# A change to a kernel

A Trainium2 kernel in raw Bass. Each change is traced through the code before it is run; then its result is given, and at the end why.

## The inputs

From the reference program:

~~~python
D_MODEL = 1024
BATCH = 1
SEQ = 1024
DEPTH = 1
HEAD_A = 64
N_HEADS_A = 8
C_A = N_HEADS_A * HEAD_A
R_DECAY = 64
R_ICLR = 64
R_VRES = 32
GN_EPS = HEAD_A * 1e-5
C_B = 512
CONV_W = 3
C_C = 512
POOL_WINDOWS = (2, 4, 8, 16)
N_POOL_GROUPS = 4
G_C = C_C // N_POOL_GROUPS
N_BRANCH = 3
BRANCH_W = 512
NORM_EPS = 1e-6
N_RWKV_IN = 4 * C_A + R_DECAY + R_ICLR
N_CONV_IN = 4 * C_B
N_POOL_IN = 2 * C_C
N_GATE_IN = N_BRANCH * D_MODEL
N_IN = N_RWKV_IN + N_CONV_IN + N_POOL_IN + N_GATE_IN
HEAD_DIM = 64
ATTN_HEADS = 8
ATTN_KV_HEADS = 2
ATTN_GROUP = ATTN_HEADS // ATTN_KV_HEADS
RET_HEADS = 8
ATTN_WIDTH = ATTN_HEADS * HEAD_DIM
KV_WIDTH = ATTN_KV_HEADS * HEAD_DIM
RET_WIDTH = RET_HEADS * HEAD_DIM
MIX_WIDTH = ATTN_WIDTH + RET_WIDTH
IN_PROJ = ATTN_WIDTH + 2 * KV_WIDTH + 4 * RET_WIDTH
WINDOW = 128
BLOCK = 128
RET_CHUNK = 128
ROPE_THETA = 10000.0
D_FF = -(-8 * D_MODEL // (3 * 256)) * 256
EPS = 1e-6
NEG_INF = -1e30
_drawn_inputs = setup_inputs
def setup_inputs(seed=0):
    out = dict(first_inputs(seed))
    for name, value in second_inputs(seed + 1).items():
        if name != "x":
            out[name + "_2"] = value
    return out
def setup_inputs(seed=0):
    import zlib
    import numpy as np
    out = dict(_drawn_inputs(seed))
    spreads = {}
    factors = {'rwkv_w_up': 8.0,
     'rwkv_a0': 3.438,
     'rwkv_gn_b': 6.503,
     'attn_norm_w_2': 4.329,
     'q_norm_w_2': 8.0,
     'k_norm_w_2': 8.0,
     'attn_sink_2': 8.0,
     'ret_norm_w_2': 8.0,
     'ffn_norm_w_2': 5.326}
    for name, (base, spread) in spreads.items():
        noise = np.random.default_rng([zlib.crc32(name.encode()), seed]).standard_normal(out[name].shape)
        drawn = base * np.exp(spread * noise) if base else spread * noise
        out[name] = __import__('jax').numpy.asarray(drawn.astype(out[name].dtype))
    for name, factor in factors.items():
        out[name] = (out[name] * factor).astype(out[name].dtype)
    return out
~~~

## The kernel

This version passes the check below. Parts that the changes do not touch are left out, as marked.

~~~python
from contextlib import ExitStack
import numpy as np
import concourse.bass as bass
from concourse import mybir
F32 = mybir.dt.float32
F32R = mybir.dt.float32r
ALU = mybir.AluOpType
ACT = mybir.ActivationFunctionType
AX_X = mybir.AxisListType.X
P = 128
D = 1024
S = 1024
HS = 512
KT = D // P
HOP = 130.0
SLACK = 0.0
EPS = 1e-6
GN_EPS = 64 * 1e-5
T_R, T_K, T_V, T_Z, T_WA = 0, 4, 8, 12, 16
T_CB, T_CC, T_CU, T_CZ = 17, 21, 25, 29
T_PU, T_PZ, T_G = 33, 37, 41
NT_IN = 65
NT_IN2 = 22
NF = 22
V_PRE, V_POST, V_ATT, V_FFN, V_MU = 0, 8, 16, 24, 32
V_KK, V_KA, V_RK, V_A0, V_GW, V_GB = 49, 53, 57, 61, 65, 69
V_CONV, V_PS, V_RET, V_QN, V_KN = 73, 85, 89, 93, 94
V_IN = 95
V_KA2, V_KA1, V_A0H, V_PSH = 95, 99, 103, 107
V_RETH = 111
V_ALL = 116
C_ID, C_TRI, C_MASK, C_BO, C_HS, C_ONE, C_INV, C_PW = 0, 128, 258, 386, 514, 516, 518, 582
C_ALL = 590
def constants():
    c = np.zeros((P, C_ALL), np.float32)
    c[:, C_ID:C_ID + P] = np.eye(P)
    s = np.arange(P)
    tri = np.zeros((P, 2, 65), np.float32)
    for q in range(2):
        for e in range(65):
            tri[(s // 64 == q) & (s % 64 < e), q, e] = -0.5 * np.exp(-0.5)
    c[:, C_TRI:C_TRI + 130] = tri.reshape(P, 130)
    t = np.arange(64)
    m = np.zeros((2, 64, 2, 64), np.float32)
    m[:, :, 0, :] = (t[:, None] < t[None, :])[None]
    m[:, :, 1, :] = (t[:, None] <= t[None, :])[None]
    c[:, C_MASK:C_MASK + P] = m.reshape(P, P)
    c[:, C_BO:C_BO + P] = (s[:, None] // 64 == s[None, :] // 64)
    c[:, C_HS:C_HS + 2] = (s[:, None] // 64 == np.arange(2)[None, :])
    c[:, C_ONE:C_ONE + 2] = 1.0
    for i in range(4):
        c[:, C_INV + 16 * i:C_INV + 16 * (i + 1)] = 1.0 / np.minimum(np.arange(16) + 1, 2 << i)
    c[:, C_PW:C_PW + 8] = -0.5
    return c
def cols(ap):
    return int(np.prod(ap.shape[1:]))
def in_psum(*aps):
    return any("PSUM" in str(x.space).upper() for x in aps if hasattr(x, "space"))
def tensor_tensor(out, in0, in1, op):
    return lambda e: e.tensor_tensor(out, in0, in1, op), (68 + 1.04 * cols(out), 148 + (165 if op == ALU.pow else 2.12) * cols(out))
def tensor_scalar(out, in0, s1, s2, op0, op1=None):
    if op1 is None:
        return lambda e: e.tensor_scalar(out, in0, s1, s2, op0), (68 + 1.04 * cols(out), 60 + 1.05 * cols(out))
    return lambda e: e.tensor_scalar(out, in0, s1, s2, op0, op1), (68 + 1.04 * cols(out), 60 + 1.05 * cols(out))
def scalar_tensor_tensor(out, in0, scalar, in1, op0, op1):
    return (lambda e: e.scalar_tensor_tensor(out=out, in0=in0, scalar=scalar, in1=in1, op0=op0, op1=op1),
            (128 + 1.04 * cols(out), 0))
def tensor_tensor_reduce(out, *args):
    return lambda e: e.tensor_tensor_reduce(out, *args), (78 + 1.04 * cols(out), 0)
def tensor_reduce(out, in_, axis, op):
    return lambda e: e.tensor_reduce(out, in_, axis, op), (68 + 1.04 * cols(in_), 0)
def tensor_copy(out, in_):
    return lambda e: e.tensor_copy(out, in_), (68 + 0.52 * cols(out), 60 + 3.4 * cols(out))
def reciprocal(out, in_):
    return lambda e: e.reciprocal(out, in_), (68 + 6.3 * cols(out), 0)
def memset(out, value):
    return lambda e: e.memset(out, value), (68 + 0.52 * cols(out), 60 + cols(out))
def activation(out, in_, func, **kw):
    return lambda e: e.activation(out, in_, func, **kw), (120 + 0.84 * cols(out), 0)
def matmul(out, lhsT, rhs, **kw):
    if lhsT.dtype == F32R:
        t = max(0.417 * cols(rhs), 59 if cols(lhsT) <= 64 else 107)
    else:
        t = max(1.667 * cols(rhs), 107 if cols(lhsT) <= 64 else 214)
    return lambda e: e.matmul(out, lhsT, rhs, **kw), (t + 3, 0)
def transpose(out, in_, ident=None):
    if ident is None:
        return lambda e: e.transpose(out, in_), (68 + 1.04 * cols(out), 0)
    return lambda e: e.transpose(out, in_, ident), (109, 0)
def dma_start(out, in_):
    return lambda e: e.dma_start(out, in_), (500, 0)
class Lane:
    def __init__(self, sem, used, times, head, which=0):
        self.sem = sem
        self.used = used
        self.times = times
        self.head = head or self
        self.which = which
        self.count = 0
        self.code = []
        self.passed = {}
        self.clock = 0.0
    def due(self, tokens):
        t = 0.0
        for x in tokens:
            if x is None:
                continue
            if isinstance(x, list):
                t = max(t, self.due(x))
            else:
                t = max(t, self.times[id(x[0]), x[1]])
        return t
    def wait(self, *tokens):
        for t in tokens:
            if t is None:
                continue
            if isinstance(t, list):
                self.wait(*t)
                continue
            sem, value = t
            if self.passed.get(id(sem), 0) < value:
                self.passed[id(sem)] = value
                self.code.append((None, sem, value))
    def spend(self, op, tokens):
        self.clock = max(self.clock, self.due(tokens) + HOP) + op[1][self.which]
    def do(self, op, *tokens):
        self.wait(*tokens)
        self.spend(op, tokens)
        self.count += 1
        self.code.append((op[0], self.sem, 1))
        self.times[id(self.sem), self.count] = self.clock
        return (self.sem, self.count)
    def quiet(self, op, *tokens):
        self.wait(*tokens)
        self.spend(op, tokens)
        self.code.append((op[0], None, 0))
    def dma(self, slot, out, in_, *tokens):
        self.wait(*tokens)
        op = dma_start(out, in_)
        self.spend(op, tokens)
        self.used[id(slot)] = slot
        slot.n += 16
        self.code.append((op[0], slot.sem, 16))
        self.times[id(slot.sem), slot.n] = self.clock + 2000 + int(np.prod(out.shape)) * 4 / 200
        return (slot.sem, slot.n)
    def early(self, tokens):
        return self.due(tokens) + HOP > max(self.clock, self.head.clock) + SLACK
    def at(self, op, *tokens):
        while self.early(tokens):
            yield
        return self.do(op, *tokens)
    def dma_at(self, slot, out, in_, *tokens):
        while self.early(tokens):
            yield
        return self.dma(slot, out, in_, *tokens)
    def play(self, e):
        for fn, sem, value in self.code:
            if fn is None:
                e.wait_ge(sem, value)
            elif sem is None:
                fn(e)
            else:
                fn(e).then_inc(sem, value)
class Slot:
    def __init__(self, t, sem=None):
        self.t = t
        self.sem = sem
        self.n = 0
        self.home = None
        self.after = []
    def done(self, *tokens):
        self.after = list(tokens)
        if self.home is not None:
            self.home.free.append(self)
class Ring:
    def __init__(self, slots):
        self.free = []
        self.add(slots)
    def add(self, slots):
        for s in slots:
            s.home = self
            self.free.append(s)
    def take(self):
        while not self.free:
            yield
        return self.free.pop(0)
def pause(n):
    for _ in range(n):
        yield
def build(nc, io, scratch="Internal"):
    ctx = ExitStack()
    def sem(name):
        return ctx.enter_context(nc.semaphore(name))
    used = {}
    times = {}
    pe = Lane(sem("pe"), used, times, None)
    act = Lane(sem("act"), used, times, pe)
    dve = Lane(sem("dve"), used, times, pe)
    pool = Lane(sem("pool"), used, times, pe, 1)
    sp = Lane(sem("sp"), used, times, pe)
    for x in (pe, act, dve, pool):
        times[id(x.sem), 0] = 0.0
    mem = {"at": 16512}
    def sb(name, shape, dt=F32):
        n = int(np.prod(shape[1:])) * 4
        t = nc.alloc_sbuf_tensor_at(name, list(shape), dt, offset=mem["at"])
        mem["at"] += (n + 31) // 32 * 32
        assert mem["at"] <= 229344, (name, mem["at"])
        return t
    def ring(name, n, shape, dt=F32, dma=False):
        return Ring([Slot(sb(f"{name}{i}", shape, dt), sem(f"{name}{i}s") if dma else None) for i in range(n)])
    def dram(name, shape):
        return nc.dram_tensor(name, shape, F32, kind=scratch).ap()
    banks = [ctx.enter_context(nc.psum_tensor(f"bank{i}", [P, 512], F32)) for i in range(8)]
    ps_main = Ring([Slot(b) for b in banks[0:2]])
    ps_side = Ring([Slot(b) for b in banks[2:5]])
    ps_z = [Slot(b) for b in banks[5:8]]
    def now():
        return [(x.sem, x.count) for x in (pe, act, dve, pool)]
    mixd = dram("mixd", [16, P, S])
    yd = dram("yd", [12, P, S])
    gd = dram("gd", [24, P, S])
    x1d = dram("x1d", [KT, P, S])
    md = dram("md", [KT, P, S])
    d1 = dram("d1", [8, 2, 16, 32, 32])
    d2 = dram("d2", [8, 2, 16, 32, 32])
    vec = sb("vec", [P, V_ALL])
    cst = sb("cst", [P, C_ALL])
    const_at = mem["at"]
    wup = sb("wup", [65, HS])
    aup = sb("aup", [P, HS])
    poolw = sb("poolw", [P, 4, P])
    xn = [[sb(f"xn{h}{x}", [P, KT, HS], F32R) for x in "hl"] for h in range(2)]
    phase_base = mem["at"]
    ident = cst[:, C_ID:C_ID + P]
    raw = ring("raw", 2, [P, 1024], dma=True)
    whl = Ring([Slot((sb(f"wh{i}", [P, 1024], F32R), sb(f"wl{i}", [P, 1024], F32R))) for i in range(2)])
    cslot = Slot(None, sem("cs"))
    units = {}
    def loader(plan, landed):
        for key, src in plan:
            r = yield from raw.take()
            landed[key] = (r, (yield from sp.dma_at(r, r.t[:, :], src, r.after)))
            yield
    def splitter(plan, landed):
        for key, src in plan:
            while key not in landed:
                yield
            w = yield from whl.take()
            r, tok = landed.pop(key)
            hi, lo = w.t
            a = yield from act.at(activation(hi[:, :], r.t[:, :], ACT.Copy), tok, w.after)
            b = (yield from pool.at(tensor_tensor(
                lo[:, :], r.t[:, :], hi[:, :].bitcast(F32), ALU.subtract), tok, a, w.after))
            r.done(a, b)
            units[key] = (w, [a, b])
            yield
    def weight(key):
        while key not in units:
            yield
        return units.pop(key)
    def gemm(bank, waits, terms):
        n = len(terms)
        out = bank
        for i, (ah, al, bh, bl, w) in enumerate(terms):
            pe.quiet(matmul(out, ah, bh, start=(i == 0), stop=False), waits if i == 0 else None, w)
            pe.quiet(matmul(out, ah, bl, start=False, stop=False))
            if i < n - 1:
                pe.quiet(matmul(out, al, bh, start=False, stop=False))
            else:
                tok = pe.do(matmul(out, al, bh, start=False, stop=True))
            yield
        return tok
    t_c = [sp.dma(cslot, vec[:, 0:V_IN], io["vec"])]
    t_x = []
    xs = sb("xs", [P, KT, S])
    xsl = [Slot(None, sem(f"xs{h}")) for h in range(2)]
    for h in range(2):
        for q in range(2):
            t = sp.dma(xsl[h], xs[:, 4 * q:4 * q + 4, HS * h:HS * h + HS],
                       io["x"][4 * q:4 * q + 4, :, HS * h:HS * h + HS].rearrange("k p s -> p k s"))
        t_x.append(t)
        if h == 0:
            t_c = sp.dma(cslot, cst[:, :], io["cst"])
            t_c = sp.dma(cslot, wup[:, :], io["wup"])
            t_c = sp.dma(cslot, aup[64:128, :], io["aup"])
            t_c = sp.dma(cslot, poolw[:, :, :], io["pool_w"].rearrange("g c d -> c g d"))
    sq = sb("sq", [P, KT, HS])
    acc = sb("acc", [P, HS])
    msq = sb("msq", [P, 4])
    rst = sb("rst", [P, 4])
    def rstd(acct, tk, msqt, rstt):
        b = yield from ps_side.take()
        for j in range(4):
            t = (yield from pe.at(matmul(b.t[:, j:j + 1], acct[:, P * j:P * j + P], cst[:, C_ONE:C_ONE + 1],
                             start=True, stop=True), tk, b.after, t_c))
        yield
        t = yield from dve.at(tensor_scalar(msqt[:, :], b.t[:, 0:4], 1.0 / D, EPS, ALU.mult, ALU.add), t)
        b.done(t)
        t = yield from pool.at(tensor_tensor(rstt[:, :], msqt[:, :], cst[:, C_PW:C_PW + 4], ALU.pow), t)
        yield
        b = yield from ps_side.take()
        for j in range(4):
            t = (yield from pe.at(matmul(b.t[:, P * j:P * j + P], rstt[:, j:j + 1].to_broadcast([P, P]), ident,
                             start=True, stop=True), t, b.after))
        yield
        return b, t
    def norm(h, src, t_src, w0, dst, buf, t_free):
        sqt, acct, msqt, rstt, nrm = buf
        tk = None
        for k in range(KT):
            a = yield from act.at(activation(sqt[:, k, :], src(k), ACT.Square), t_src(k), t_free)
            if k == 1:
                tk = yield from dve.at(tensor_tensor(acct[:, :], sqt[:, 0, :], sqt[:, 1, :], ALU.add), a, t_free)
            elif k > 1:
                tk = yield from dve.at(tensor_tensor(acct[:, :], acct[:, :], sqt[:, k, :], ALU.add), a, tk)
            yield
# ... lines 318 to 337 left out
    def drive(main):
        while True:
            queued = len(pe.code)
            try:
                next(main)
            except StopIteration:
                return
            for s in list(streams):
                try:
                    next(s)
                except StopIteration:
                    streams.remove(s)
            if len(pe.code) == queued:
                pe.clock += 100.0
    xtok = [None, None]
    def start():
        for h in range(2):
            xtok[h] = yield from norm(
                h, lambda k, h=h: xs[:, k, HS * h:HS * h + HS], lambda k, h=h: t_x[h], V_PRE, xn[h],
                (sq, acc, msq, rst, sq), [None] if h == 0 else [(pe.sem, pe.count), (act.sem, act.count), (pool.sem, pool.count)])
# ... lines 358 to 373 left out
        s.after = [pool.do(memset(s.t[:, 0:16], 0.0), t_start)] + t_start
# ... lines 375 to 378 left out
    def in_group(n, h, w, wt):
        b = yield from ps_main.take()
        hi, lo = w.t
        tok = yield from gemm(b.t[:, :], b.after, [
            (hi[:, P * k:P * k + P], lo[:, P * k:P * k + P], xn[h][0][:, k, :], xn[h][1][:, k, :],
             [wt, xtok[h][k]]) for k in range(KT)])
        return b, tok
    def store(slot, dst, src, *tokens):
        t = sp.dma(slot, dst, src, *tokens)
        slot.done(t)
        return t
# ... lines 390 to 450 left out
    def silu_tiles(n, w, wt, sz):
        for h in range(2):
            b, t = yield from in_group(n, h, w, wt)
            v = sz.t[:, 16 + HS * h:16 + HS * h + HS]
            ta = act.do(activation(v, b.t[:, :], ACT.Tanh, scale=0.5), t, sz.after)
            td = dve.do(scalar_tensor_tensor(out=v, in0=v, scalar=1.0, in1=b.t[:, :],
                                                                   op0=ALU.add, op1=ALU.mult), ta)
            b.done(td)
        w.done(t)
        return td
    def pool_tiles(i):
# ... lines 462 to 471 left out
        for m in range(i + 1):
# ... lines 473 to 477 left out
            yield
        o = s2 if a is s1 else s1
        iv = cst[:, C_INV + 16 * i:C_INV + 16 * i + 16]
        t1 = dve.do(tensor_tensor(o.t[:, 16:32], a.t[:, 16:32], iv, ALU.mult), tl, t_c, o.after)
# ... lines 482 to 502 left out
    def gate_tile(n, w, wt):
        g = yield from st.take()
        for h in range(2):
            b, t = yield from in_group(T_G + n, h, w, wt)
            ta = act.do(activation(g.t[:, 16 + HS * h:16 + HS * h + HS], b.t[:, :], ACT.Tanh, scale=0.5),
                        t, g.after)
            b.done(ta)
        w.done(t)
        tok_g[n] = store(g, gd[n], g.t[:, 16:16 + S], ta)
# ... lines 512 to 524 left out
    NSEG = 8
# ... lines 526 to 559 left out
    shared = {"chain": [None], "gn": [None], "prep": [None]}
    flags = {}
    def rwkv():
        t0 = [dve.do(memset(tw[64:65, :], 1.0), t_start),
# ... lines 564 to 571 left out
        for s in range(NSEG):
            yield from rwkv_prep(s)
            yield from rwkv_chain(s)
            if "gn" in flags:
                while not flags["gn"]:
                    yield
            flags["gn"] = False
            streams.append(rwkv_out(s))
        while not flags["gn"]:
            yield
        flags["rwkv"] = True
    def rwkv_prep(s):
        t0 = P * s
# ... lines 585 to 588 left out
        def seg(n, a, z):
            return mixd[n:n + 4, :, a:z].rearrange("i p s -> p i s")
# ... lines 591 to 636 left out
        t_e = tb
        ts = yield from dve.at(tensor_scalar(sc[0:64, :], b3.t[0:64, 0:16], 1e-24, None, ALU.max), ts, fr, shared["prep"])
        b3.done(ts)
        ts = yield from dve.at(reciprocal(sc[0:64, :], sc[0:64, :]), ts)
# ... lines 641 to 816 left out
    def rwkv_out(s):
# ... lines 818 to 857 left out
        ya.after = [td]
        tok_y[0] = td
        shared["gn"] = [t, t1, (pool.sem, pool.count)]
        flags["gn"] = True
    drive(phase1())
    mem["at"] = phase_base + 2 * 4096 + 2 * 8192
    done_rwkv = []
    def wait_rwkv():
        while "rwkv" not in flags:
            yield
    drive(wait_rwkv())
    t_p1 = now() + [tok_y[0]] + [x.after for x in st.free]
    ps_side.add(ps_z)
    for z in ps_z:
        z.after = z.after + t_p1[:4]
    def fresh(slot, tokens):
        slot.after = list(tokens)
        return slot
    yh = [sb(f"y{x}", [P, 12, HS], F32R) for x in "hl"]
# ... lines 877 to 884 left out
    outs = [sb("out0", [P, KT, HS])]
    xrs = [Slot(sb("xr0", [P, KT, HS]), sem("xr0s"))]
    assert mem["at"] == phase_base
    mem["at"] = phase_base + 2 * 4096 + 2 * 8192
    outs.append(sb("out1", [P, KT, HS]))
    xrs.append(Slot(sb("xr1", [P, KT, HS]), sem("xr1s")))
    mem["at"] = keep
    wb = {h: [(("br", h, u), io["w_br"][u]) for u in range(12)] for h in range(2)}
    wo = {h: [(("out", h, n), io["w_out"][n]) for n in range(8)] for h in range(2)}
    plan3 = wb[0] + wo[0] + wb[1] + wo[1]
    streams.append(loader(plan3, landed))
    streams.append(splitter(plan3, landed))
    tok_yh = {}
    tok_m = {}
    tok_out = {}
    tok_x1 = {}
    def y_load(h, free):
        for q in (4, 7, 10, 1):
            s = yield from gring.take()
            ids = [10, 11, 0] if q == 10 else [q, q + 1, q + 2]
            for j, i in enumerate(ids):
                t = yield from sp.dma_at(s, s.t[:, j, :], yd[i, :, HS * h:HS * h + HS], tok_y[i] if i > 3 else tok_y[0], s.after)
            yield
            for j, i in enumerate(ids):
                ta = yield from act.at(activation(yh[0][:, i, :], s.t[:, j, :], ACT.Copy), t, free)
                tb = yield from pool.at(tensor_tensor(yh[1][:, i, :], s.t[:, j, :], yh[0][:, i, :].bitcast(F32), ALU.subtract), ta, free)
                tok_yh[h, i] = [ta, tb]
                yield
            s.done(ta, tb)
    gates = {}
    def gate_load(h):
        gv = gd.rearrange("(b n) p s -> n p b s", b=3)
        for n in range(KT):
            s = yield from gring.take()
            gates[h, n] = (s, (yield from sp.dma_at(s, s.t[:, :, :], gv[n, :, :, HS * h:HS * h + HS], s.after,
                                     [tok_g[8 * b + n] for b in range(3)])))
            yield
    def half_streams(h, free):
        yield from y_load(h, free)
        yield from gate_load(h)
    def proj(h):
        held = {}
        idx = 0
        for n in range(KT):
            m = t = None
            for br in (1, 2, 0):
                terms = []
                for k in range(4):
                    u, o = divmod(idx, 8)
                    if u not in held:
                        held[u] = yield from weight(("br", h, u))
                    (wh, wl), wt = held[u][0].t, held[u][1]
                    yk = 4 * br + k
                    while (h, yk) not in tok_yh:
                        yield
                    terms.append((wh[:, P * o:P * o + P], wl[:, P * o:P * o + P], yh[0][:, yk, :], yh[1][:, yk, :],
                                  [wt, tok_yh[h, yk]]))
                    idx += 1
                b = yield from ps_main.take()
                tok = yield from gemm(b.t[:, :], b.after, terms)
                if idx % 8 == 0:
                    held.pop(idx // 8 - 1)[0].done(tok)
                while (h, n) not in gates:
                    yield
                g, tg = gates[h, n]
                p = yield from pring.take()
                td = dve.do(scalar_tensor_tensor(out=p.t[:, :], in0=g.t[:, br, :], scalar=1.0, in1=b.t[:, :],
                                                 op0=ALU.add, op1=ALU.mult), tok, tg, p.after)
                b.done(td)
                if m is None:
                    m, t = p, td
                else:
                    t = dve.do(tensor_tensor(m.t[:, :], m.t[:, :], p.t[:, :], ALU.add), td, t)
                    p.done(t)
            g.done(td)
            ta = act.do(activation(mh[0][:, n, :], m.t[:, :], ACT.Copy), t, shared.get("mfree"), t_p1)
            tb = dve.do(tensor_tensor(mh[1][:, n, :], m.t[:, :], mh[0][:, n, :].bitcast(F32), ALU.subtract), ta,
                        shared.get("mfree"), t_p1)
            m.done(ta, tb)
            tok_m[h, n] = [ta, tb]
        return tok
    def out_proj(h):
        for n in range(KT):
            w, wt = yield from weight(("out", h, n))
            hi, lo = w.t
            b = yield from ps_main.take()
            tok = yield from gemm(b.t[:, :], b.after, [
                (hi[:, P * k:P * k + P], lo[:, P * k:P * k + P], mh[0][:, k, :], mh[1][:, k, :], [wt, tok_m[h, k]])
                for k in range(KT)])
            w.done(tok)
            ta = act.do(activation(outs[h][:, n, :], b.t[:, :], ACT.Copy, scale=0.5), tok, shared["outfree"])
            b.done(ta)
            tok_out[h, n] = ta
        shared["mfree"] = tok
    def sum_squares(src, wait_src, tk_free):
        tk = prev = None
        for k in range(KT):
            w = yield from wait_src(k)
            p = yield from pring.take()
            ta = yield from act.at(activation(p.t[:, :], src(k), ACT.Square), w, p.after)
            if k == 0:
                prev = (p, ta)
            elif k == 1:
                tk = yield from dve.at(tensor_tensor(acc3[:, :], prev[0].t[:, :], p.t[:, :], ALU.add), ta, prev[1], tk_free)
                prev[0].done(tk)
                p.done(tk)
            else:
                tk = yield from dve.at(tensor_tensor(acc3[:, :], acc3[:, :], p.t[:, :], ALU.add), ta, tk)
                p.done(tk)
            yield
        return tk
    def post(h):
        out, xr = outs[h], xrs[h]
        tx = yield from sp.dma_at(xr, xr.t[:, :, :], io["x"][:, :, HS * h:HS * h + HS].rearrange("k p s -> p k s"), shared["outfree"])
        def w_out(k):
            while (h, k) not in tok_out:
                yield
            return tok_out[h, k]
        tk = yield from sum_squares(lambda k: out[:, k, :], w_out, shared.get("accfree"))
        b, t1 = yield from rstd(acc3, tk, ms3, rs3)
        tp = {}
        for k in range(KT):
            p = yield from pring.take()
            t = (yield from dve.at(scalar_tensor_tensor(out=p.t[:, :], in0=out[:, k, :], scalar=vec[:, V_POST + k:V_POST + k + 1],
                                            in1=b.t[:, :], op0=ALU.mult, op1=ALU.mult), t1, p.after, tok_out[h, k]))
            lane = pool if k % 2 else dve
            tp[k] = yield from lane.at(tensor_tensor(xr.t[:, k, :], p.t[:, :], xr.t[:, k, :], ALU.add), t, tx)
            p.done(tp[k])
            if k % 2:
                yield
        b.done(t)
        def w_x(k):
            return tp[k]
            yield
        tk = yield from sum_squares(lambda k: xr.t[:, k, :], w_x, (pe.sem, pe.count))
        for q in range(2):
            tok_x1[h, q] = (yield from sp.dma_at(xr, x1d[4 * q:4 * q + 4, :, HS * h:HS * h + HS].rearrange("k p s -> p k s"),
                                  xr.t[:, 4 * q:4 * q + 4, :], [tp[4 * q + j] for j in range(4)]))
        b, t1 = yield from rstd(acc3, tk, ms3, rs3)
        toks = []
        for k in range(KT):
            p = yield from pring.take()
            t = (yield from dve.at(scalar_tensor_tensor(out=p.t[:, :], in0=xr.t[:, k, :], scalar=vec[:, V_ATT + k:V_ATT + k + 1],
                                            in1=b.t[:, :], op0=ALU.mult, op1=ALU.mult), t1, p.after))
            th = yield from act.at(activation(xn[h][0][:, k, :], p.t[:, :], ACT.Copy), t, shared["outfree"])
            tl = (yield from pool.at(tensor_tensor(xn[h][1][:, k, :], p.t[:, :], xn[h][0][:, k, :].bitcast(F32), ALU.subtract),
                         th, shared["outfree"]))
            p.done(tl, th)
            toks.append([th, tl])
            if k % 2:
                yield
        b.done(t)
        shared["accfree"] = (pe.sem, pe.count)
        xtok[h] = toks
        shared["outend"] = now() + [tok_x1[h, 0], tok_x1[h, 1]]
        flags["post", h] = True
    def phase3():
        for h in range(2):
            shared["outfree"] = t_p1 if h == 0 else [shared["yfree"], now()]
            tok = yield from proj(h)
            shared["yfree"] = tok
            if h == 0:
                streams.append(half_streams(1, [tok]))
            else:
                shared["outfree"] = [tok]
                while ("post", 0) not in flags:
                    yield
                shared["outfree"] = [tok, shared["outend"]]
            streams.append(post(h))
            yield from out_proj(h)
        while ("post", 1) not in flags:
            yield
    streams.append(half_streams(0, t_p1))
    drive(phase3())
    R0 = phase_base + 2 * 4096 + 2 * 8192
    t_p3 = [tok_out[1, KT - 1]] + [x.after for x in gring.free] + [(pe.sem, pe.count)]
    mem["at"] = R0
    pt_r = Ring([fresh(Slot([sb(f"pt{x}{i}", [P, HS], F32R) for x in "hl"]), t_p3) for i in range(2)])
    sm = sb("sm", [P, 4, 384])
    kz = sb("kz", [P, 8, 2, 128])
    stt = sb("stt", [P, 2, 8, 64])
    sg = Ring([fresh(Slot(sb(f"sg{i}", [P, S]), sem(f"sg{i}s")), t_p3) for i in range(5)])
    rt_r = Ring([fresh(Slot(sb(f"rt{i}", [P, S]), sem(f"rt{i}s")), t_p3) for i in range(1)])
    cos = sb("cos", [P, S])
    sin = sb("sin", [P, S])
    dmt = sb("dmt", [P, 8, P])
    xi = sb("xi", [P, 4, 2, P])
    amask = sb("amask", [P, 384])
    dec = sb("dec", [P, 32])
    zet = sb("zet", [P, 16])
    gch = sb("gch", [P, 8])
    rq_s = sb("rq_s", [P, 8, 8])
    rk_s = sb("rk_s", [P, 16])
    sml = sb("sml", [P, 80])
    ret_s = sb("ret_s", [P, 32])
    os_r = Ring([fresh(Slot(sb(f"os{i}", [64, HS]), sem(f"os{i}s")), t_p3) for i in range(1)])
    h_at = mem["at"]
    vhl = [sb(f"v{x}", [P, 8, P], F32R) for x in "hl"]
    kd = Slot(sb("kd", [P, 2, S]), sem("kds"))
    qat = [sb(f"qa{i}", [P, S]) for i in range(4)]
    vtm = sb("vtm", [P, 8, P])
    ro = sb("ro", [P, 4, P])
    keep = mem["at"]
    mem["at"] = const_at
    rsq = sb("rsq", [P, HS])
    inn = [sb(f"inn{i}", [P, 4, 128]) for i in range(2)]
    mem["at"] = keep
    c2 = Slot(None, sem("c2s"))
    for dst, src in ((cos, io["cos"]), (sin, io["sin"]), (amask, io["amask"]), (dec, io["dec"])):
        t_c2 = sp.dma(c2, dst[:, :], src, t_p3)
    idx = Slot(dmt, sem("idxs"))
    t_idx = sp.dma(idx, kz[:, 0:2, :, :].rearrange("p a b c -> p (a b c)")[:, 0:512], io["idx"], t_p3)
    order2 = [4, 5, 0, 1, 2, 3]
    for i in range(4):
        order2 += [14 + i, 10 + i, 6 + i, 18 + i]
    AHEAD = 4
    plan4 = [(("in2", n, 0), io["w_in2"][n]) for n in order2[:AHEAD]]
    plan4 += [(("in2", n, 1), io["w_in2"][n]) for n in order2[:AHEAD]]
    plan4 += [(("in2", n, 2), io["w_in2"][n]) for n in order2[AHEAD:]]
    for h in range(2):
        plan4 += [(("o2", h, n), io["w_out2"][n]) for n in range(8)]
        if h == 0:
            plan4 += [(("o2", h, 8), io["w_out2"].rearrange("n p c -> p n c")[:, :, 7 * P:8 * P])]
    for g0 in range(0, NF, 4):
        fs = range(g0, min(g0 + 4, NF))
        for f in fs:
            plan4 += [(("g", f), io["w_gate"][f]), (("u", f), io["w_up"][f])]
        plan4 += [(("d", f), io["w_down"][f]) for f in fs]
    streams.append(loader(plan4, landed))
    streams.append(splitter(plan4, landed))
    tok_md = {}
    rdy = {}
    def tables():
        t = (yield from dve.at(tensor_scalar(
            sml[:, 0:24], dec[:, 0:24], -1.0, None, ALU.mult), t_c2))
        t = yield from dve.at(tensor_tensor(dec[:, 0:24], dec[:, 0:24], sml[:, 0:24], ALU.min), t)
        n1 = kz[:, 0, 0, :]
        n2 = kz[:, 0, 1, :]
        ar_ = [kz[:, 1, 0, :], kz[:, 1, 1, :]]
        for h in range(8):
            a = yield from dve.at(tensor_scalar(dmt[:, h, :], n1, dec[:, h:h + 1], None, ALU.mult), t, t_idx)
            a = (yield from dve.at(scalar_tensor_tensor(out=dmt[:, h, :], in0=n2, scalar=dec[:, 8 + h:9 + h], in1=dmt[:, h, :],
                                            op0=ALU.mult, op1=ALU.add), a))
            a = yield from act.at(activation(dmt[:, h, :], dmt[:, h, :], ACT.Exp), a)
            if h % 2:
                yield
        rdy["dmt"] = a
        for i in range(4):
            for d in range(2):
                a = yield from act.at(activation(xi[:, i, d, :], ar_[d], ACT.Exp, scale=dec[:, 16 + 2 * i + d:17 + 2 * i + d]), t, t_idx)
        for d in range(2):
            a = yield from act.at(activation(zet[:, 8 * d:8 * d + 8], dec[:, 8 * d:8 * d + 8], ACT.Exp, scale=dec[:, 24 + d:25 + d]), t)
        a = yield from act.at(activation(gch[0:64, :], dec[0:64, 0:8], ACT.Exp, scale=128.0), t)
        a = yield from act.at(activation(gch[64:128, :], dec[64:128, 8:16], ACT.Exp, scale=128.0), t)
        rdy["tab"] = a
        yield
    def in2_group(n, h, w, wt):
        b = yield from ps_main.take()
        hi, lo = w.t
        tok = yield from gemm(b.t[:, :], b.after, [
            (hi[:, P * k:P * k + P], lo[:, P * k:P * k + P], xn[h][0][:, k, :], xn[h][1][:, k, :],
             [wt, xtok[h][k]]) for k in range(KT)])
        return b, tok
    def plain(x, scale=1.0):
        def evac(h, b, t):
            a = act.do(activation(x.t[:, HS * h:HS * h + HS], b.t[:, :], ACT.Copy, scale=scale), t, x.after)
            b.done(a)
            return a
        return evac
    def gated(x):
        def evac(h, b, t):
            v = x.t[:, HS * h:HS * h + HS]
            a = act.do(activation(v, b.t[:, :], ACT.Tanh, scale=0.5), t, x.after)
            a = dve.do(scalar_tensor_tensor(out=v, in0=v, scalar=1.0, in1=b.t[:, :], op0=ALU.add, op1=ALU.mult), a)
            b.done(a)
            return a
        return evac
    def rope(x, t_x, dst, t_dst):
        xs_ = yield from rt_r.take()
        for q in range(4):
            p0, p1 = 32 * q, 32 * (q ^ 1)
            t = yield from sp.dma_at(xs_, xs_.t[p0:p0 + 32, :], x.t[p1:p1 + 32, :], t_x, xs_.after)
        a = yield from dve.at(tensor_tensor(x.t[:, :], x.t[:, :], cos[:, :], ALU.mult), t_x, t, t_c2)
        yield from pause(3)
        b = yield from pool.at(tensor_tensor(xs_.t[:, :], xs_.t[:, :], sin[:, :], ALU.mult), t, t_c2)
        yield from pause(4)
        c = yield from dve.at(tensor_tensor(dst, x.t[:, :], xs_.t[:, :], ALU.add), a, b, t_dst)
        xs_.done(c)
        return c
    def head_norm(n, x, t_x, w):
        sq_ = yield from rt_r.take()
        ta = yield from act.at(activation(sq_.t[:, :], x.t[:, :], ACT.Square), t_x, sq_.after)
        tw_ = yield from act.at(activation(x.t[:, :], x.t[:, :], ACT.Copy, scale=w), t_x)
        yield from pause(2)
        b = yield from ps_side.take()
        for j in range(8):
            t = (yield from pe.at(matmul(b.t[:, 2 * j:2 * j + 2], sq_.t[:, P * j:P * j + P], cst[:, C_HS:C_HS + 2],
                             start=True, stop=True), ta, b.after))
        sq_.done(t)
        yield
        o = sml[:, 16 * n:16 * n + 16]
        t = yield from dve.at(tensor_scalar(o, b.t[:, 0:16], 1.0 / 64, EPS, ALU.mult, ALU.add), t)
        b.done(t)
        return o, t, tw_
    def k_side(x, t_x):
        o, t, tw_ = yield from head_norm(0, x, t_x, vec[:, V_KN:V_KN + 1])
        pw = cst[:, C_PW:C_PW + 1].to_broadcast([P, 16])
        t = yield from pool.at(tensor_tensor(rk_s[:, :], o, pw, ALU.pow), t)
        tr = yield from rope(x, tw_, x.t[:, :], None)
        bb = []
        for j in range(2):
            b = yield from ps_side.take()
            for q in range(4):
                for kv in range(2):
                    c = 2 * (4 * j + q) + kv
                    tb = (yield from pe.at(matmul(b.t[64 * kv:64 * kv + 64, P * q:P * q + P], rk_s[:, c:c + 1].to_broadcast([P, 64]), ident,
                                      start=True, stop=True), t, b.after))
            yield
            r = []
            for kv in range(2):
                rows = slice(64 * kv, 64 * kv + 64)
                r.append((yield from dve.at(tensor_tensor(kd.t[rows, kv, HS * j:HS * j + HS], x.t[rows, HS * j:HS * j + HS],
                                              b.t[rows, :], ALU.mult), tb, tr, t_p3)))
            b.done(r)
            bb += r
        x.done(bb)
        t = yield from sp.dma_at(kd, kd.t[64:128, 0, :], kd.t[0:64, 0, :], bb)
        t = yield from sp.dma_at(kd, kd.t[0:64, 1, :], kd.t[64:128, 1, :], bb)
        rdy["k"] = [t, bb]
    def v_side(x, t_x):
        for j in range(2):
            b = yield from ps_side.take()
            for q in range(4):
                t = yield from pe.at(transpose(b.t[:, P * q:P * q + P], x.t[:, P * (4 * j + q):P * (4 * j + q) + P], ident), t_x, b.after)
            yield
            hi, lo = vhl[0][:, 4 * j:4 * j + 4, :].rearrange("p a b -> p (a b)"), vhl[1][:, 4 * j:4 * j + 4, :].rearrange("p a b -> p (a b)")
            ta = yield from act.at(activation(hi, b.t[:, :], ACT.Copy), t, t_p3)
            td = yield from dve.at(tensor_tensor(lo, b.t[:, :], hi.bitcast(F32), ALU.subtract), ta, t_p3)
            b.done(td)
        x.done(t)
        rdy["v"] = [ta, td]
    def q_side(i, x, t_x):
        o, t, tw_ = yield from head_norm(1 + i, x, t_x, vec[:, V_QN:V_QN + 1])
        pw = cst[:, C_PW:C_PW + 1].to_broadcast([P, 16])
        t = yield from pool.at(tensor_tensor(o, o, pw, ALU.pow), t)
        t = yield from pool.at(tensor_scalar(rq_s[:, :, 2 * i:2 * i + 2], o.rearrange("p (b h) -> p b h", b=8), 0.125, None, ALU.mult), t)
        while ("post", 1) not in flags:
            yield
        tr = yield from rope(x, tw_, qat[i][:, :], [shared["outend"]])
        x.done(tr)
        rdy["q", i] = [tr, t]
    def attention():
        for kv in range(2):
            for key in ("k", "v", ("q", 2 * kv), ("q", 2 * kv + 1)):
                while key not in rdy:
                    yield
            need = [rdy["k"], rdy["v"], rdy["q", 2 * kv], rdy["q", 2 * kv + 1]]
            for b in range(8):
                j0, j1 = max(0, b - 1), min(8, b + 2)
                nk = j1 - j0
                W = P * nk
# ... lines 1246 to 1250 left out
                for hh in range(4):
# ... lines 1252 to 1257 left out
                    t = (yield from dve.at(tensor_tensor_reduce(sm[:, hh, 0:W], bank.t[:, 0:W], mk, rq_s[:, b, h:h + 1], -3.0e38,
                                                    ALU.add, ALU.max, mx[:, hh:hh + 1]), t, t_c2, fs))
                    bank.done(t)
                    tt_.append(t)
                sk = sinks[:, 4 * kv:4 * kv + 4]
                t = yield from dve.at(tensor_tensor(mx, mx, sk, ALU.max), tt_, t_c2)
                t1 = yield from dve.at(tensor_scalar(nm, mx, -1.0, None, ALU.mult), t)
                t2 = yield from dve.at(tensor_tensor(es, sk, mx, ALU.subtract), t)
# ... lines 1266 to 1305 left out
        shared["attend"] = now() + [t]
        flags["att"] = True
    def roped(x, t_x, key):
        rdy[key] = yield from rope(x, t_x, x.t[:, :], None)
    def retention(i, xv, tv0, xk, xq):
        while "tab" not in rdy:
            yield
        prev = shared.get("ret", [])
# ... lines 1314 to 1321 left out
        xv.done(t)
        while ("rk", i) not in rdy:
            yield
        tks = rdy["rk", i]
# ... lines 1326 to 1368 left out
        for hh in range(2):
            bkv[hh][0].done(t_s)
        while ("rq", i) not in rdy:
            yield
        tqs = rdy["rq", i]
# ... lines 1374 to 1380 left out
        for j in range(2):
# ... lines 1382 to 1430 left out
            shared["rot"] = t1
            while ("rg", i, j) not in rdy:
                yield
            yield
# ... lines 1435 to 1443 left out
        shared["ret"] = [(pe.sem, pe.count), (dve.sem, dve.count), (act.sem, act.count)]
        flags["ret", i] = True
    sinks = sb("sinks", [P, 8])
    t_c2 = sp.dma(c2, sinks[:, :], io["sink"], t_p3)
    def phase4():
        streams.append(tables())
        first = {}
        for h in range(2):
            if h == 1:
                while ("post", 1) not in flags:
                    yield
            for n in order2[:AHEAD]:
# ... lines 1456 to 1503 left out
    def mix_load(h):
        for k in range(KT):
            key = ("a", h) if k < 4 else (k, h)
            if k == 4:
                while "att" not in flags:
                    yield
            while key not in tok_md or (k < 4 and "att" not in flags):
                yield
            x = yield from sg.take()
# ... lines 1513 to 1520 left out
    def h_group(h, n, terms):
        b = yield from ps_main.take()
        tok = yield from gemm(b.t[:, :], b.after, terms)
        d = hh_[h].t[:, n, :]
        td = dve.do(tensor_tensor(d, d, b.t[:, :], ALU.add), tok, t_ld[h], tok_h.get((h, n)))
        b.done(td)
        tok_h[h, n] = td
        return tok
    def mterm(w, wt, h, k, o):
        while (h, k) not in tok_mx:
            yield
        return (w.t[0][:, P * o:P * o + P], w.t[1][:, P * o:P * o + P], xn[h][0][:, k, :], xn[h][1][:, k, :],
                [wt, tok_mx[h, k]])
    def ffn_norm(h, t_free):
        tk = prev = None
        for k in range(KT):
            while ("hdone", h, k) not in flags:
                yield
            p = yield from tring.take()
# ... lines 1540 to 1553 left out
        toks = []
        while ("o2done", h) not in flags:
            yield
        t_free = flags["o2done", h]
        for k in range(KT):
            p = yield from tring.take()
# ... lines 1560 to 1569 left out
        b.done(t)
        flags["ffn", h] = True
    def phase5():
        streams.append(mix_load(0))
        while "att" not in flags:
            yield
        for h in range(2):
# ... lines 1577 to 1585 left out
        streams.append(mix_load(1))
        while ("ret", 3) not in flags:
            yield
        free = now()
# ... lines 1590 to 1593 left out
        for n in range(KT):
            t = yield from h_group(0, n, [(yield from mterm(w, wt, 0, KT - 1, n))])
            flags["hdone", 0, n] = True
        w.done(t)
        flags["o2done", 0] = t
        streams.append(ffn_norm(1, None))
        for n in range(KT):
# ... lines 1601 to 1605 left out
            w.done(t)
            flags["hdone", 1, n] = True
        flags["o2done", 1] = t
        free = now() + [x.after for x in sg.free]
        whl.add([fresh(x, free) for x in w_slots])
        aring.add([fresh(x, free) for x in a_slots])
    aring = Ring([])
    def ffn_group(w, wt, h):
        b = yield from ps_main.take()
        hi, lo = w.t
        while ("ffn", h) not in flags:
            yield
        tok = yield from gemm(b.t[:, :], b.after, [
            (hi[:, P * k:P * k + P], lo[:, P * k:P * k + P], xn[h][0][:, k, :], xn[h][1][:, k, :], [wt, xtok[h][k]])
            for k in range(KT)])
        return b, tok
# ... lines 1622 to 1635 left out
    def phase6():
        for g0 in range(0, NF, 4):
# ... lines 1638 to 1643 left out
            for f, h in sched:
                if f not in held:
                    a = yield from aring.take()
                    held[f] = [a, {}] + [(yield from weight(("g", f))), (yield from weight(("u", f)))]
# ... lines 1648 to 1678 left out
        def _(e):
            sp.play(e)
        @block.tensor
        def _(e):
            pe.play(e)
        @block.scalar
        def _(e):
            act.play(e)
        @block.vector
        def _(e):
            dve.play(e)
        @block.gpsimd
        def _(e):
            pool.play(e)
    ctx.close()
def layout(inputs):
    f = lambda n: np.asarray(inputs[n], np.float32)
    cols = lambda v: v.reshape(-1, P).T
    def pack(w):
        k, n = w.shape
        return np.ascontiguousarray(w.reshape(k // P, P, n // P, P).transpose(2, 1, 0, 3).reshape(n // P, P, k))
    def branch(w):
        t = w[[1, 2, 0]].reshape(3, 4, P, KT, P).transpose(3, 0, 1, 2, 4).reshape(12, 8, P, P)
        return np.ascontiguousarray(t.transpose(0, 2, 1, 3).reshape(12, P, 1024))
    vec = np.concatenate([
# ... lines 1704 to 1707 left out
        np.tile(f("q_norm_w_2")[0], 2)[:, None], np.tile(f("k_norm_w_2")[0], 2)[:, None]], axis=1)
    inv = 10000.0 ** (-np.arange(0, 64, 2, dtype=np.float32) / np.float32(64))
    ang = (np.arange(S, dtype=np.float32)[None, :] * inv.astype(np.float32)[:, None]).astype(np.float32)
    cos = np.tile(np.cos(ang), (4, 1)).astype(np.float32)
    sin = np.tile(np.concatenate([-np.sin(ang), np.sin(ang)]), (2, 1)).astype(np.float32)
# ... lines 1713 to 1753 left out
def kernel(**inputs):
    import concourse.bacc as bacc
    from concourse.bass_utils import run_bass_kernel_spmd
    nc = bacc.Bacc("TRN2", target_bir_lowering=False, num_devices=1)
    arrays = {"in_" + k: v for k, v in layout(inputs).items()}
    io = {k[3:]: nc.dram_tensor(k, v.shape, F32, kind="ExternalInput").ap() for k, v in arrays.items()}
    io["out"] = nc.dram_tensor("out", [KT, P, S], F32, kind="ExternalOutput").ap()
    build(nc, io)
    r = run_bass_kernel_spmd(nc, [arrays], core_ids=[0])
    return np.ascontiguousarray(r.results[0]["out"].reshape(D, S).T)[None]
~~~

## The check

Each version is built for the chip and then run in the instruction-level simulator with its race detector on. The run must end, and the outputs must be finite and agree with the reference within bounds. A version can fail by a data race, a semaphore race, a deadlock, NaN or inf, wrong values, a read of memory that it has not written, or a refusal by the build. The simulator fills memory that was never written with NaN and refuses most reads of bytes that still belong to an earlier tile. The race detector takes semaphore waits and drains, with what follows from them, as order. Queue order serves between TensorE's matmuls and transposes, except in the row-tile case below; on another engine it does not order a compute instruction's write after an earlier compute instruction's read, whatever the distance. It also counts as data races, when nothing orders them, two engines on one PSUM bank and 32-partition quadrant, reads included; two matmuls from different row tiles of one tiling mode into one bank and quadrant; and two Pool instructions in which different Q7 cores both read or both write the same 16 partitions, the cores being counted from each operand's start partition. A wait on an engine's compute instruction covers its earlier compute instructions. Most reads of SBUF or PSUM bytes last written under another tensor's name are refused, padding included.

## Change 1, to the kernel above

~~~diff
--- before.py
+++ after.py
@@ -13,7 +13,7 @@
 HS = 512
 KT = D // P
 HOP = 130.0
-SLACK = 0.0
+SLACK = 1600.0
 EPS = 1e-6
 GN_EPS = 64 * 1e-5
 T_R, T_K, T_V, T_Z, T_WA = 0, 4, 8, 12, 16
@@ -144,7 +144,7 @@
         self.times[id(slot.sem), slot.n] = self.clock + 2000 + int(np.prod(out.shape)) * 4 / 200
         return (slot.sem, slot.n)
     def early(self, tokens):
-        return self.due(tokens) + HOP > max(self.clock, self.head.clock) + SLACK
+        return self.due(tokens) + HOP > max(self.clock, self.head.clock) + (0.0 if self.head is self else SLACK)
     def at(self, op, *tokens):
         while self.early(tokens):
             yield
@@ -1052,8 +1052,6 @@
                 shared["outfree"] = [tok, shared["outend"]]
             streams.append(post(h))
             yield from out_proj(h)
-        while ("post", 1) not in flags:
-            yield
     streams.append(half_streams(0, t_p1))
     drive(phase3())
     R0 = phase_base + 2 * 4096 + 2 * 8192
~~~

### Trace

1. The diff, in order.
   - Hunk 1: `SLACK` goes from 0.0 to 1600.0. It is used only in `early`.
   - Hunk 2: `early` adds 0.0 for the lane that is its own head (`pe`, built with head `None`) and `SLACK` for act, dve, pool and sp. No buffer is named.
   - Hunk 3: `phase3` loses `while ("post", 1) not in flags: yield`. `drive(phase3())` may now return with `post(1)` unfinished. The code after it touches `R0`, `t_p3`, `pt_r`, `sm`, `kz`, `sg`, and the DMAs on `c2` and `idx`.

2. Hunks 1 and 2. `at` yields while `early(tokens)` holds, then calls `do`, which calls `self.wait(*tokens)` first. With SLACK 1600, an act instruction due at clock 5000 is queued once the larger clock reaches 3530 (5000 + 130 - 1600), not 5130. Its `wait_ge` is still emitted. Does earlier queueing remove a wait? No: only the position in the queue moves. Can it make a cycle? Every token is returned by `do` or `dma` of an instruction already emitted, so a wait always points to something earlier in emission order. That holds for the printed lines; snapshots in left-out lines cannot be judged.

3. Hunk 3, what the removed loop held. `drive` returns at once on `StopIteration` from main, before it advances the streams. Before the change, main stayed alive until `flags["post", h] = True`, at the end of `post(1)`. Now main ends after `out_proj(1)`. Its last trip, n = 7, runs from gemm through `act.do(... outs[h][:, 7, :] ...)` to `tok_out[1, 7]` with no yield after the gemm's last one, then reaches the generator's end. So no stream runs between the creation of `tok_out[1, 7]` and the return.

4. Where is `post(1)` then? Its first `sum_squares` calls `w_out(k)`, which yields while `(h, k) not in tok_out`. For k = 7 it cannot have passed. Therefore the Square of `out[:, 7, :]`, the first `rstd(1)`, all eight reads of `out[:, k, :]` by `scalar_tensor_tensor`, the updates of `xr1`, and the x1d stores are not yet emitted.

5. Which bytes does `post(1)` still use? `mem["at"] = phase_base + 2 * 4096 + 2 * 8192` precedes `outs.append(sb("out1", [P, KT, HS]))`. `R0` is the same expression. Relative to R0, out1 is 8·512·4 = 16384 bytes, 0..16384, and xr1 is 16384..32768. Plane k = 7 of out1 is 14336..16384.

6. New tiles from R0: four `pt` tiles of 2048, 0..8192; `sm` 4·384·4 = 6144, 8192..14336; `kz` 8192, 14336..22528; `stt` 22528..26624; sg0 26624..30720; sg1 30720..34816. So `kz[:, 0:2, :, :]`, 512 floats, is exactly out1 plane 7, and sg0 and most of sg1's first half lie in xr1 planes 5 to 7.

7. Is the write of `kz` held back by something else? `t_idx = sp.dma(idx, kz[:, 0:2, ...], io["idx"], t_p3)` is emitted straight after the return, by `dma` and not `dma_at`. `t_p3` is `tok_out[1, KT - 1]`, the `after` lists of free gring slots, and `(pe.sem, pe.count)`. The gring tokens come from y and gate users. The pe count now stops at the last gemm of `out_proj(1)`; the matmuls of `post(1)`'s rstd, which formerly made this token cover the Squares through acc3, are not in it.

8. From the other side, the Square of plane 7 waits on `tok_out[1, 7]` and `p.after`, and the later `scalar_tensor_tensor` on t1, `p.after` and `tok_out[1, 7]`. None names `idx.sem`. SP queue position cannot help either: act and dve are other queues, and the Trainium skill's DMA page states that the order an author has is the completion semaphore. So a DMA write of out1 plane 7 and the Square's read of it are unordered.

9. Do phase 4's own guards close this? `phase4` waits for `("post", 1)` before h == 1 and `q_side` before rope, with `shared["outend"]`. The idx DMA is emitted before `drive` of phase 4 starts, so neither applies. The same gap can reach sg0 and sg1: their `after` is `t_p3`, and the h = 0 groups run without the flag. cos and sin, at 51200 to 59392, lie beyond xr1.

10. Weighing. Earlier queueing closes by its tokens. The overlap of idx with out1 plane 7 follows on every schedule, since the Square is always emitted after the return. If the DMA lands before a read, the read would also meet bytes under another name, and values would be wrong; yet the unordered pair exists either way, and the Square soon after `tok_out[1, 7]` is likely to meet it first. A data race is the forecast.

Verdict before the run: it fails with a data race (chance of passing: 4 in 100).

### Result

The version failed with a data race.

~~~text
RaceCondition: Single-core race (core 0)
WRITE(kz_134) without proper synchronization with prior op READ(out1_127) which is Activation instruction #559, but this WRITE is only synchronized with Activation instructions through #558. The current op is SDMA packets on HWDGE queue of SP (qSPDynamicHW) engines 0,1,2,3,4,5,6,7,8,9,10,11,12,13,14,15 (#347 on engine 0).
Prior Instruction I-14951 : ACT Activation wait:S[act]>=558 out=[dt.float32@pr3_119_set:[[512, 128], [1, 512]]] in=[dt.float32@out1_127_set+3584:[[4096, 128], [1, 512]], 0, 1, 0] func=ActivationFunctionType.Square  update:S[act]++1
Current Instruction I-912 :  SP DMACopy out=[dt.float32@kz_134_set:[[2048, 128], [1, 512]]] in=[dt.float32@in_idx_set:[[512, 128], [1, 512]]] queue=qSPDynamicHW mode=Copy oob_is_err=True cce_op=AluOpType.bypass single_packet=False ant_dge_precooked=True  update:S[idxs]+=16
~~~

## Trying a fix

Steps 3 to 8 already found it: kz_134 is the idx DMA, out1_127+3584 is plane 7, and #559 is its Square, one past the covered #558. Hunk 3 removed the needed wait: post(1) must be emitted before t_p3 and all reuse from R0.

~~~diff
--- before.py
+++ after.py
@@ -1053,4 +1053,6 @@
             streams.append(post(h))
             yield from out_proj(h)
+        while ("post", 1) not in flags:
+            yield
     streams.append(half_streams(0, t_p1))
     drive(phase3())
~~~

With post(1) emitted first, the PE count in t_p3 includes its second rstd, whose acc3 input follows every Square and scaled read of out1. That closes the idx write, and weight loads again queue behind the x1d stores before sg is reused. No space or semaphore is added. SLACK stays at 1600.0; its earlier queueing keeps every wait, but phases 4 to 6 have not been reached cleanly, and snapshots in left-out lines remain a risk. Passing is likely. Chance of passing: 79 in 100.

The patched version passed the check.

The pass confirms that emitting `post(1)` before `t_p3` cures the fault, with `SLACK` still 1600.0; the patched version was not run on a chip. It takes back hunk 3 whole, giving up queueing phase 4 work while `post(1)` is unfinished. Hunks 1 and 2 passed together, with the loop restored. The forecast that weight loads come between the x1d stores and the reuse of sg guesses in part at left-out `phase4` lines. No further printed place needs mending.

## Why change 1 failed

The deciding rule comes from the check and the message: a DMA write must be ordered by semaphore waits or drains, directly or through what follows from them, after an engine's earlier read of the same bytes. Before the change, the loop let `(pe.sem, pe.count)` include the matmuls of both `rstd` calls, and those of the second follow all the reads of `out1`. A chip would be exposed too, since the Trainium skill's architecture page calls unsynchronized access to the same memory a real hazard; the damage itself was not run.

The trace in hindsight. Steps 3 to 7 decided it and hold: main's exit, the byte overlap, and the tokens in `t_p3`.

Step 2 is inexact where it says that every token is returned by `do` or `dma`. Printed lines also build tokens from counts, as `(pe.sem, pe.count)` and `now()` do. These too name only instructions already emitted, so its conclusion about cycles stands.

Step 6 is imprecise in "most of sg1's first half": sg1 starts at 30720 and xr1 ends at 32768, so all 2048 bytes of that half lie in xr1 plane 7.

Step 9's possible gap at sg0 and sg1 rests on partly left-out `phase4` lines and was not run in isolation; the patched version has the restored loop there. Its pass agrees with step 2 that the earlier queueing is harmless in this kernel, though only with hunks 1 and 2 together and the loop in place.

To carry over. When a wait in the building generator is removed, check which instructions are still unemitted when the driver returns, and whether token snapshots such as `(pe.sem, pe.count)` that guard reused bytes still cover the old tile's last readers.
